# A change to a kernel

A Trainium2 kernel in Tile for eight cores. Each change is traced through the code before it is run; then its result is given, and at the end why.

## The inputs

From the reference program:

~~~python
D_MODEL = 2048
BATCH = 1
SEQ = 512
DEPTH = 1
MIX_WIDTH = D_MODEL
CONV_CH = MIX_WIDTH // 2
CONV_GROUPS = 8
CONV_K = 31
GDN_HEAD_DIM = 128
GDN_V_HEADS = (MIX_WIDTH // 2) // GDN_HEAD_DIM
GDN_QK_HEADS = GDN_V_HEADS // 2
GDN_K_WIDTH = GDN_QK_HEADS * GDN_HEAD_DIM
GDN_V_WIDTH = GDN_V_HEADS * GDN_HEAD_DIM
SHORT_CONV_K = 4
CHUNK = 64
D_FF = ((8 * D_MODEL // 3 + 255) // 256) * 256
FFN_CONV_K = 3
EPS = 1e-6
IN_WIDTH = 2 * CONV_CH + 2 * GDN_K_WIDTH + 2 * GDN_V_WIDTH + 2 * GDN_V_HEADS
kernel_name = "hymba_style_conformer_conv_gated_deltanet_convffn"
_drawn_inputs = setup_float32
def setup_float32(seed: int = 0) -> dict:
    key = jax.random.key(0)
    ks = jax.random.split(key, 24)
    L = DEPTH
    def nrm(k, shape, scale):
        return jax.random.normal(k, shape, jnp.float32) * scale
    dt = jnp.exp(jax.random.uniform(ks[10], (L, GDN_V_HEADS), jnp.float32,
                                    np.log(1e-3).astype(np.float32), np.log(1e-1).astype(np.float32)))
    return {
        "x": nrm(ks[0], (BATCH, SEQ, D_MODEL), 1.0),
        "mix_norm_g": 1.0 + nrm(ks[1], (L, D_MODEL), 0.02),
        "w_in": nrm(ks[2], (L, D_MODEL, IN_WIDTH), D_MODEL ** -0.5),
        "conv_dw_w": nrm(ks[3], (L, CONV_K, CONV_CH), CONV_K ** -0.5),
        "conv_dw_b": nrm(ks[4], (L, CONV_CH), 0.02),
        "conv_ln_g": 1.0 + nrm(ks[5], (L, CONV_CH), 0.02),
        "conv_ln_b": nrm(ks[6], (L, CONV_CH), 0.02),
        "conv_pw_w": nrm(ks[7], (L, CONV_CH, CONV_CH), CONV_CH ** -0.5),
        "conv_pw_b": nrm(ks[8], (L, CONV_CH), 0.02),
        "gdn_conv_w": nrm(ks[9], (L, SHORT_CONV_K, 2 * GDN_K_WIDTH + GDN_V_WIDTH), SHORT_CONV_K ** -0.5),
        "gdn_a_log": jnp.log(jax.random.uniform(ks[11], (L, GDN_V_HEADS), jnp.float32, 1.0, 16.0)),
        "gdn_dt_bias": dt + jnp.log(-jnp.expm1(-dt)),
        "gdn_norm_g": 1.0 + nrm(ks[12], (L, GDN_HEAD_DIM), 0.02),
        "w_out": nrm(ks[13], (L, MIX_WIDTH, D_MODEL), MIX_WIDTH ** -0.5),
        "ffn_norm_g": 1.0 + nrm(ks[14], (L, D_MODEL), 0.02),
        "w_up": nrm(ks[15], (L, D_MODEL, 2 * D_FF), D_MODEL ** -0.5),
        "ffn_conv_w": nrm(ks[16], (L, FFN_CONV_K, D_FF), FFN_CONV_K ** -0.5),
        "ffn_conv_b": nrm(ks[17], (L, D_FF), 0.02),
        "w_down": nrm(ks[18], (L, D_FF, D_MODEL), D_FF ** -0.5),
        "final_norm_g": 1.0 + nrm(ks[19], (D_MODEL,), 0.02),
    }
def setup_float32(seed=0):
    import zlib
    import numpy as np
    out = dict(_drawn_inputs(seed))
    spreads = {}
    factors = {'mix_norm_g': 3.407,
     'conv_dw_b': 19.443,
     'conv_ln_g': 44.416,
     'conv_ln_b': 52.816,
     'conv_pw_b': 35.264,
     'gdn_norm_g': 7.378,
     'ffn_norm_g': 11.71,
     'ffn_conv_b': 16.857,
     'final_norm_g': 8.491}
    for name, (base, spread) in spreads.items():
        noise = np.random.default_rng([zlib.crc32(name.encode()), seed]).standard_normal(out[name].shape)
        drawn = base * np.exp(spread * noise) if base else spread * noise
        out[name] = __import__('jax').numpy.asarray(drawn.astype(out[name].dtype))
    for name, factor in factors.items():
        out[name] = (out[name] * factor).astype(out[name].dtype)
    return out
def setup_inputs():
    return {k: jnp.asarray(v).astype(jnp.bfloat16) for k, v in setup_float32(0).items()}
~~~

## The kernel

This version passes the check below. Parts that the changes do not touch are left out, as marked.

~~~python
from concourse import mybir
import concourse.bass as bass
BF = mybir.dt.bfloat16
F32 = mybir.dt.float32
I32 = mybir.dt.int32
ALU = mybir.AluOpType
ACTF = mybir.ActivationFunctionType
GRP = [list(range(8))]
EPS = 1e-6
AX8 = ("core_a", "core_b", "hbm")
def input_shard_spec():
    return {
        "ffn_norm_g": (None, AX8),
        "conv_dw_w": (None, None, AX8),
        "conv_dw_b": (None, AX8),
        "conv_ln_g": (None, AX8),
        "conv_ln_b": (None, AX8),
        "conv_pw_w": (None, None, AX8),
        "conv_pw_b": (None, AX8),
        "w_out": (None, None, AX8),
        "ffn_conv_w": (None, None, AX8),
        "ffn_conv_b": (None, AX8),
        "w_down": (None, AX8, None),
    }
def kernel(tc, ins, outs):
    nc = tc.nc
    out = outs[0]
    PE, DVE, ACT, POOL, SP = nc.tensor, nc.vector, nc.scalar, nc.gpsimd, nc.sync
    with tc.sbuf_pool(name="keep", bufs=1) as kp, tc.psum_pool(name="ps", bufs=1) as pp:
        mix_cm = tc.sbuf_pool(name="mix", bufs=1)
        mp = mix_cm.__enter__()
        def T(shape, dt=BF, name=None, pool=None, tag=None, bufs=None):
            kw = {}
            if tag is not None:
                kw["tag"] = tag
            if bufs is not None:
                kw["bufs"] = bufs
            return (pool or mp).tile(shape, dt, name=name, **kw)
        def PS(shape, dt=F32, name=None, tag="ps", bufs=4):
            return pp.tile(shape, dt, name=name, tag=tag, bufs=bufs)
        epst = T([128, 1], F32, name="epst", pool=kp)
        DVE.memset(epst[:], EPS)
        def rsqrt(dst, src, scale):
            n = dst.shape[0]
            ACT.activation(dst, src, ACTF.Ln, scale=scale, bias=epst[0:n])
            ACT.activation(dst, dst, ACTF.Exp, scale=-0.5)
        x = T([128, 4, 4, 512], name="x")
        xsrc = ins["x"][0].rearrange("(t p) (c d) -> p t c d", p=128, c=4)
        wkq = T([128, 16, 2, 128], name="wkq", tag="w0")
        win = ins["w_in"][0]
        pid = SP.partition_id()
        hp = pid // 2
        def ld_w(dst, off):
            SP.dma_start(out=dst, in_=win[:, off].rearrange("(k p) c -> p k c", p=128))
        prm1 = T([16, 128], name="prm1")
        ACT.dma_start(out=prm1[:], in_=ins["mix_norm_g"][0].rearrange("(r c) -> r c", c=128))
        for c in range(4):
            SP.dma_start(out=x[:, :, c, :], in_=xsrc[:, :, c, :])
            rows = slice(c * 512, (c + 1) * 512)
            SP.dma_start(out=wkq[:, 4 * c:4 * c + 4, 0, :],
                         in_=win[rows, bass.ds(hp * 128 + 2560, 128)].rearrange("(k p) c -> p k c", p=128))
            SP.dma_start(out=wkq[:, 4 * c:4 * c + 4, 1, :],
                         in_=win[rows, bass.ds(hp * 128 + 2048, 128)].rearrange("(k p) c -> p k c", p=128))
        wba = T([128, 16, 16], name="wba")
        ACT.dma_start(out=wba[:], in_=win[:, 5120:5136].rearrange("(k p) c -> p k c", p=128))
        prm2 = T([96, 128], name="prm2")
        POOL.memset(prm2[:], 0.0)
        pidg = ACT.partition_id()
        hpg = pidg // 2
        ACT.dma_start(out=prm2[0:31, :], in_=ins["conv_dw_w"][0])
        for i, nm in enumerate(["conv_dw_b", "conv_ln_g", "conv_ln_b", "conv_pw_b"]):
            ACT.dma_start(out=prm2[31 + i:32 + i, :], in_=ins[nm][:, :])
        ACT.dma_start(out=prm2[35:36, :], in_=ins["gdn_norm_g"][:, :])
        gw = ins["gdn_conv_w"][0]
        ACT.dma_start(out=prm2[36:40, :], in_=gw[:, bass.ds(hpg * 128, 128)])
        ACT.dma_start(out=prm2[40:44, :], in_=gw[:, bass.ds(hpg * 128 + 512, 128)])
        ACT.dma_start(out=prm2[44:48, :], in_=gw[:, bass.ds(pidg * 128 + 1024, 128)])
        ACT.dma_start(out=prm2[48:50, :], in_=ins["ffn_norm_g"][0].rearrange("(r c) -> r c", c=128))
        for w in range(3):
            ACT.dma_start(out=prm2[50 + 5 * w:55 + 5 * w, :],
                          in_=ins["ffn_conv_w"][0, w, 0:640].rearrange("(r c) -> r c", c=128))
        ACT.dma_start(out=prm2[65:70, :], in_=ins["ffn_conv_b"][0, 0:640].rearrange("(r c) -> r c", c=128))
        ACT.dma_start(out=prm2[70:73, 0:64], in_=ins["ffn_conv_w"][0, :, 640:704])
        ACT.dma_start(out=prm2[73:74, 0:64], in_=ins["ffn_conv_b"][:, 640:704])
        alog = T([128, 2, 8], name="alog")
        ACT.dma_start(out=alog[:, 0, :], in_=ins["gdn_a_log"][:, :].to_broadcast([128, 8]))
        ACT.dma_start(out=alog[:, 1, :], in_=ins["gdn_dt_bias"][:, :].to_broadcast([128, 8]))
        wag = T([128, 16, 2, 128], name="wag", tag="w1")
        ld_w(wag[:, :, 0, :], bass.ds(pid * 128, 128))
        ld_w(wag[:, :, 1, :], bass.ds(pid * 128 + 1024, 128))
        wvz = T([128, 16, 2, 128], name="wvz", tag="w2")
        ld_w(wvz[:, :, 0, :], bass.ds(pid * 128 + 3072, 128))
        ld_w(wvz[:, :, 1, :], bass.ds(pid * 128 + 4096, 128))
        xr = T([128, 4, 256], name="xr")
        SP.dma_start(out=xr[:], in_=ins["x"][0, :, bass.ds(pid * 256, 256)].rearrange("(t p) c -> p t c", p=128))
        wpw = T([128, 8, 128], name="wpw")
        SP.dma_start(out=wpw[:], in_=ins["conv_pw_w"][0].rearrange("(k p) c -> p k c", p=128))
        wo = T([128, 16, 256], name="wo", pool=kp)
        SP.dma_start(out=wo[:], in_=ins["w_out"][0].rearrange("(k p) c -> p k c", p=128))
        wup = T([128, 16, 2, 704], name="wup", pool=kp)
        for k in range(0, 16, 4):
            rows = slice(k * 128, (k + 4) * 128)
            for s in range(2):
                SP.dma_start(out=wup[:, k:k + 4, s, :],
                             in_=ins["w_up"][0, rows, bass.ds(pid * 704 + 5632 * s, 704)].rearrange(
                                 "(k p) c -> p k c", p=128))
        gfin = T([128, 256], name="gfin", pool=kp)
        for q in range(8):
            ACT.dma_start(out=gfin[q * 16:(q + 1) * 16, :],
                          in_=ins["final_norm_g"][q * 256:(q + 1) * 256].unsqueeze(0).to_broadcast([16, 256]))
        ii = T([128, 128], I32, name="ii")
        jj = T([128, 128], I32, name="jj")
        POOL.iota(ii[:], [[1, 128]], base=0, channel_multiplier=0)
        POOL.iota(jj[:], [[0, 128]], base=0, channel_multiplier=1)
        xo = T([128, 128], I32, name="xo")
        DVE.tensor_tensor(xo[:], ii[:], jj[:], ALU.bitwise_xor)
        iif = T([128, 128], F32, name="iif")
        jjf = T([128, 128], F32, name="jjf")
        xof = T([128, 128], F32, name="xof")
        DVE.tensor_copy(iif[:], ii[:])
        DVE.tensor_copy(jjf[:], jj[:])
        DVE.tensor_copy(xof[:], xo[:])
        identb = T([128, 128], name="identb", pool=kp)
        DVE.tensor_tensor(identb[:], iif[:], jjf[:], ALU.is_equal)
        identf = T([128, 128], F32, name="identf", pool=kp)
        DVE.tensor_tensor(identf[:], iif[:], jjf[:], ALU.is_equal)
        onesb = T([128, 128], name="onesb", pool=kp)
        DVE.memset(onesb[:], 1.0)
        onesf = T([128, 128], F32, name="onesf", pool=kp)
        DVE.memset(onesf[:], 1.0)
        uf = T([128, 128], F32, name="uf")
        DVE.tensor_tensor(uf[:], iif[:], jjf[:], ALU.is_ge)
        minc = T([128, 128], name="minc")
        DVE.tensor_tensor(minc[:], iif[:], jjf[:], ALU.is_ge)
        mstr = T([128, 128], name="mstr")
        DVE.tensor_tensor(mstr[:], jjf[:], iif[:], ALU.is_gt)
        yl = T([128, 128], F32, name="yl")
        DVE.tensor_tensor(yl[:], xof[:], mstr[:], ALU.mult)
# ... lines 139 to 144 left out
        cmat = T([128, 128], name="cmat")
        DVE.tensor_scalar(cmat[:], identf[:], -1.0 / 128, None, ALU.add)
        onesm = T([128, 128], name="onesm")
        DVE.memset(onesm[:], 1.0 / 128)
        bsum = T([128, 128], F32, name="bsum", pool=kp)
        xm = T([128, 128], I32, name="xm")
        DVE.tensor_scalar(xm[:], xo[:], 15, None, ALU.bitwise_and)
        xmf = T([128, 128], F32, name="xmf")
        DVE.tensor_copy(xmf[:], xm[:])
        DVE.tensor_scalar(bsum[:], xmf[:], 0.0, None, ALU.is_equal)
        pst = PS([128, 16], BF, name="pst")
        PE.transpose(pst[:], prm1[:], identb[0:16, 0:16])
        gmix = T([128, 16], F32, name="gmix")
        ACT.copy(gmix[:], pst[:])
        pst2 = PS([128, 96], BF, name="pst2")
        PE.transpose(pst2[:], prm2[:], identb[0:96, 0:96])
        prm = T([128, 96], F32, name="prm", pool=kp)
        DVE.tensor_copy(prm[:], pst2[:])
        def col(i):
            return prm[:, i:i + 1]
        dgk = T([128, 8, 128], name="dgk")
        for i in range(8):
            POOL.tensor_scalar(dgk[:, i, :], identb[:], col(36 + i), None, ALU.mult)
        dgw = T([128, 31, 128], name="dgw")
        wh = T([128, 31], F32, name="wh")
        DVE.tensor_scalar(wh[:], prm[:, 0:31], 0.5, None, ALU.mult)
        for i in range(31):
            POOL.tensor_scalar(dgw[:, i, :], identb[:], wh[:, i:i + 1], None, ALU.mult)
        dgv = T([128, 4, 128], name="dgv")
        for i in range(4):
            POOL.tensor_scalar(dgv[:, i, :], identb[:], col(44 + i), None, ALU.mult)
        xg = T([128, 16, 512], name="xg")
        ss = T([128, 4, 4], F32, name="ss")
        psk = PS([128, 512], name="psk", tag="acc", bufs=3)
        psq = PS([128, 512], name="psq", tag="acc", bufs=3)
        for c in range(4):
            for kk in range(4):
                k = 4 * c + kk
                px = PS([128, 4, 128], BF, name=f"px{k}")
                for t in range(4):
                    PE.transpose(px[:, t, :], x[:, t, c, kk * 128:(kk + 1) * 128], identb[:])
                if k % 2 == 0:
                    DVE.tensor_scalar(xg[:, k, :].rearrange("p (t f) -> p t f", t=4), px[:], gmix[:, k:k + 1], None, ALU.mult)
                else:
                    ACT.activation(xg[:, k, :].rearrange("p (t f) -> p t f", t=4), px[:], ACTF.Copy, scale=gmix[:, k:k + 1])
                PE.matmul(psk[:], wkq[:, k, 0, :], xg[:, k, :], start=(k == 0), stop=(k == 15))
                PE.matmul(psq[:], wkq[:, k, 1, :], xg[:, k, :], start=(k == 0), stop=(k == 15))
            for t in range(4):
                if t % 2 == 0:
                    junk = T([128, 512], name=f"junk{c}{t}", tag="junkd", bufs=2)
                    DVE.scalar_tensor_tensor(junk[:], x[:, t, c, :], 1.0, x[:, t, c, :], ALU.mult, ALU.mult,
                                             accum_out=ss[:, t, c:c + 1])
                else:
                    junk = T([128, 512], name=f"junk{c}{t}", tag="junka", bufs=2)
                    ACT.activation(junk[:], x[:, t, c, :], ACTF.Square, accum_out=ss[:, t, c:c + 1])
# ... lines 200 to 202 left out
        rsqrt(rst[:], sst[:], 1.0 / 2048)
        def row_bcast(dst_ps, colsrc):
            for c in range(4):
                dg = T([128, 128], F32, name="dgt", tag="dgt", bufs=4)
                DVE.tensor_scalar(dg[:], identf[:], colsrc(c), None, ALU.mult)
                PE.matmul(dst_ps[:, c * 128:(c + 1) * 128], onesf[:], dg[:], start=True, stop=True)
# ... lines 209 to 256 left out
        ef = T([128, 4, 4], F32, name="ef")
        ACT.activation(ef[:], fac[:], ACTF.Exp)
        eg = T([128, 512], name="eg")
        ACT.activation(eg[:], pgr[:], ACTF.Exp)
        dif = T([128, 512], F32, name="dif", tag="f32", bufs=5)
        for c in range(4):
# ... lines 263 to 265 left out
        dmx = T([128, 512], F32, name="dmx", tag="f32", bufs=5)
        DVE.tensor_scalar(dmx[:], dif[:], 0.0, None, ALU.max)
        dT = T([128, 4, 128], name="dT")
        ACT.activation(dT[:].rearrange("p c f -> p (c f)"), dmn[:], ACTF.Exp)
        dB = T([128, 4, 128], name="dB")
        for c in range(4):
            ACT.activation(dB[:, c, :], dmx[:, c * 128:(c + 1) * 128], ACTF.Exp, scale=-1.0, bias=lnb[:, c:c + 1])
        DVE.tensor_tensor(dT[:], dT[:], minc[:].unsqueeze(1).to_broadcast([128, 4, 128]), ALU.mult)
        def short_conv(psrc, dg, nm):
            buf = T([128, 515], name=f"cb{nm}")
            DVE.memset(buf[:, 0:3], 0.0)
            DVE.tensor_tensor(buf[:, 3:515], psrc[:], rsb[:], ALU.mult)
            pc = PS([128, 512], name=f"pc{nm}")
            for j in range(4):
                PE.matmul(pc[:], dg(j), buf[:, j:j + 512], start=(j == 0), stop=(j == 3))
            s = T([128, 512], name=f"s{nm}")
            ACT.activation(s[:], pc[:], ACTF.Silu)
            return s
        def l2n(s, nm, scale):
            sq = T([128, 512], name=f"sq{nm}", tag="SQ", bufs=2)
            DVE.tensor_tensor(sq[:], s[:], s[:], ALU.mult)
            pn = PS([128, 512], name=f"pn{nm}")
            PE.matmul(pn[:], onesb[:], sq[:], start=True, stop=True)
            r = T([128, 512], F32, name=f"r{nm}", tag="f32", bufs=5)
            rsqrt(r[:], pn[:], 1.0)
            n = T([128, 4, 128], name=f"n{nm}")
            DVE.scalar_tensor_tensor(n[:].rearrange("p c f -> p (c f)"), s[:], scale, r[:], ALU.mult, ALU.mult)
            return n
        ks = short_conv(psk, lambda j: dgk[:, 4 + j, :], "k")
        qs = short_conv(psq, lambda j: dgk[:, j, :], "q")
        kn = l2n(ks, "k", 1.0)
        qn = l2n(qs, "q", 128.0 ** -0.5)
        pkk = PS([128, 4, 128], name="pkk")
        for c in range(4):
            PE.matmul(pkk[:, c, :], kn[:, c, :], kn[:, c, :], start=True, stop=True)
        lb = T([128, 4, 128], name="lb")
        DVE.tensor_tensor(lb[:], pkk[:], dB[:], ALU.mult)
# ... lines 303 to 341 left out
        DVE.tensor_tensor(qg[:].rearrange("p c f -> p (c f)"), qn[:].rearrange("p c f -> p (c f)"), eg[:], ALU.mult)
        pkt = PS([128, 4, 128], BF, name="pkt")
        for c in range(4):
            PE.transpose(pkt[:, c, :], kn[:, c, :], identb[:])
        kbg = T([128, 4, 128], name="kbg")
        kd = T([128, 4, 128], name="kd")
        for c in range(4):
            DVE.tensor_scalar(kbg[:, c, :], pkt[:, c, :], ef[:, 1, c:c + 1], None, ALU.mult)
            ACT.activation(kd[:, c, :], pkt[:, c, :], ACTF.Copy, scale=ef[:, 2, c:c + 1])
        def proj(w, s, nm):
            p = PS([128, 512], name=f"pj{nm}", tag="acc", bufs=3)
            for k in range(16):
                PE.matmul(p[:], w[:, k, s, :], xg[:, k, :], start=(k == 0), stop=(k == 15))
            return p
        pa = proj(wag, 0, "a")
        av = T([128, 512], name="av")
        DVE.tensor_tensor(av[:], pa[:], rsb[:], ALU.mult)
        pg = proj(wag, 1, "g")
        ag = T([128, 512], name="ag")
        DVE.tensor_tensor(ag[:], pg[:], rsb[:], ALU.mult)
        th = T([128, 512], name="th")
        ACT.activation(th[:], ag[:], ACTF.Tanh, scale=0.5)
        ub = T([128, 542], name="ub")
        DVE.memset(ub[:, 0:30], 0.0)
        DVE.scalar_tensor_tensor(ub[:, 30:542], th[:], 1.0, av[:], ALU.add, ALU.mult)
        pu = PS([128, 512], name="pu", tag="acc", bufs=3)
        for j in range(31):
            PE.matmul(pu[:], dgw[:, j, :], ub[:, j:j + 512], start=(j == 0), stop=(j == 30))
        uv = T([128, 512], name="uv")
        ACT.activation(uv[:], pu[:], ACTF.Identity, bias=col(31))
        pcn = PS([128, 512], name="pcn")
        PE.matmul(pcn[:], cmat[:], uv[:], start=True, stop=True)
        sqc = T([128, 512], name="sqc", tag="SQ", bufs=2)
        ACT.activation(sqc[:], pcn[:], ACTF.Square)
        pvr = PS([128, 512], name="pvr")
        PE.matmul(pvr[:], onesm[:], sqc[:], start=True, stop=True)
        rl = T([128, 512], F32, name="rl", tag="f32", bufs=5)
        rsqrt(rl[:], pvr[:], 1.0)
        un = T([128, 512], F32, name="un", tag="f32", bufs=5)
        DVE.tensor_tensor(un[:], pcn[:], rl[:], ALU.mult)
        umine = T([128, 512], name="umine")
        ACT.activation(umine[:], un[:], ACTF.Silu, scale=col(32), bias=col(33))
        uall = T([128, 8, 512], name="uall", tag="w0")
        def gather(dst, src, pat, stream):
            with tc.collective(replica_groups=GRP, shared_outs=[d[:] for d in dst], sems=1, stream=stream) as cc:
                inc = 0
                for d, s, p in zip(dst, src, pat):
                    inc += cc.remote_dma_broadcast_einops(d[:], s[:], remote_sem=cc.sems[0], repeat=p)
                cc.wait_inc(cc.sems[0], inc, acquire=[d[:] for d in dst])
        gather([uall], [umine], ["R p f -> S p R f"], "u")
        pv = proj(wvz, 0, "v")
        vs = short_conv(pv, lambda j: dgv[:, j, :], "v")
        pvt = PS([128, 4, 128], BF, name="pvt")
        for c in range(4):
            PE.transpose(pvt[:, c, :], vs[:, c * 128:(c + 1) * 128], identb[:])
        vb = T([128, 4, 128], name="vb")
        for c in range(4):
            DVE.tensor_scalar(vb[:, c, :], pvt[:, c, :], ef[:, 0, c:c + 1], None, ALU.mult)
        pz = proj(wvz, 1, "z")
        zz = T([128, 512], name="zz")
        DVE.tensor_tensor(zz[:], pz[:], rsb[:], ALU.mult)
        zs = T([128, 512], name="zs")
        ACT.activation(zs[:], zz[:], ACTF.Silu)
        pw_ = PS([128, 4, 128], name="pw_")
        for c in range(4):
            PE.matmul(pw_[:, c, :], tt[:, c, :], kbg[:, c, :], start=True, stop=True)
        wt = T([128, 4, 128], name="wt")
        ACT.copy(wt[:], pw_[:])
        pwT = PS([128, 4, 128], name="pwT")
        for c in range(4):
            PE.matmul(pwT[:, c, :], kbg[:, c, :], tt[:, c, :], start=True, stop=True)
        nwT = T([128, 4, 128], name="nwT")
        DVE.tensor_scalar(nwT[:], pwT[:], -1.0, None, ALU.mult)
        pu2 = PS([128, 4, 128], name="pu2")
        for c in range(4):
            PE.matmul(pu2[:, c, :], tt[:, c, :], vb[:, c, :], start=True, stop=True)
        uu = T([128, 4, 128], name="uu")
        ACT.copy(uu[:], pu2[:])
        pA = PS([128, 3, 128], name="pA")
        for c in range(3):
            PE.matmul(pA[:, c, :], wt[:, c, :], kd[:, c, :], start=True, stop=True)
        aT = T([128, 3, 128], name="aT")
        for c in range(1, 3):
# ... lines 425 to 465 left out
        for h in range(2):
            tk = slice(h * 256, (h + 1) * 256)
            p1 = PS([128, 2, 256], name=f"p1{h}", tag="acc", bufs=3)
            for m in range(2):
                for t in range(2):
                    PE.matmul(p1[:, m, t * 128:(t + 1) * 128], xr[:, 2 * h + t, m * 128:(m + 1) * 128], identb[:],
                              start=(t == 0), stop=False, skip_group_check=True)
                for k in range(8):
                    PE.matmul(p1[:, m, :], wo[:, k, m * 128:(m + 1) * 128], aall[:, k, tk], start=False, stop=False,
                              skip_group_check=True)
                for k in range(8):
                    PE.matmul(p1[:, m, :], wo[:, 8 + k, m * 128:(m + 1) * 128], oall[:, k, tk], start=False,
                              stop=(k == 7), skip_group_check=True)
            p1s.append(p1)
        mix_cm.__exit__(None, None, None)
        late_cm = tc.sbuf_pool(name="late", bufs=1, reuse_waits="tile")
        lp = late_cm.__enter__()
        wdn = T([128, 6, 2048], name="wdn", pool=lp)
        SP.dma_start(out=wdn[:, 0:3, :], in_=ins["w_down"][0, 0:384, :].rearrange("(k p) c -> p k c", p=128))
        SP.dma_start(out=wdn[:, 3:5, :], in_=ins["w_down"][0, 384:640, :].rearrange("(k p) c -> p k c", p=128))
        SP.dma_start(out=wdn[0:64, 5, :], in_=ins["w_down"][0, 640:704, :])
        for h in range(2):
            p1 = p1s[h]
            xgm = T([128, 2, 256], name=f"xgm{h}", pool=lp)
            for m in range(2):
                DVE.tensor_scalar(xgm[:, m, :], p1[:, m, :], col(48 + m), None, ALU.mult)
            sqx = T([128, 2, 256], name=f"sqx{h}", pool=lp)
            ACT.activation(sqx[:], p1[:], ACTF.Square)
            pss = PS([1, 256], name=f"pss{h}")
            for m in range(2):
                PE.matmul(pss[:], onesb[:, 0:1], sqx[:, m, :], start=(m == 0), stop=(m == 1))
            ssm = T([1, 256], F32, name=f"ssm{h}", pool=lp)
            DVE.tensor_copy(ssm[:], pss[:])
            xgh = T([128, 8, 512], name=f"xgh{h}", pool=lp)
            ssh = T([8, 256], F32, name=f"ssh{h}", pool=lp)
            with tc.collective(replica_groups=GRP, shared_outs=[xgh[:], ssh[:]], sems=1, stream=f"x{h}") as cc:
                inc = cc.remote_dma_broadcast_einops(xgh[:], xgm[:].rearrange("p m t -> p (m t)"), remote_sem=cc.sems[0],
                                                     repeat="R p f -> S p R f")
                inc += cc.remote_dma_broadcast_einops(ssh[:], ssm[:], remote_sem=cc.sems[0], repeat="R p t -> S (R p) t")
                cc.wait_inc(cc.sems[0], inc, acquire=[xgh[:], ssh[:]])
            x1g.append(xgh)
            ssr.append(ssh)
            xb = T([128, 2, 256], name=f"xb{h}", pool=lp)
            DVE.tensor_copy(xb[:], p1[:])
            pxt = PS([128, 2, 256], BF, name=f"pxt{h}")
            for t in range(2):
                for m in range(2):
                    PE.transpose(pxt[:, t, m * 128:(m + 1) * 128], xb[:, m, t * 128:(t + 1) * 128], identb[:])
            xrow = T([128, 2, 256], name=f"xrow{h}", pool=lp)
            ACT.copy(xrow[:], pxt[:])
            xrs = T([128, 2, 256], name=f"xrs{h}", pool=lp)
            with tc.collective(replica_groups=GRP, shared_outs=[xrs[:]], sems=1, stream=f"r{h}") as cc:
                inc = cc.remote_dma_broadcast_einops(xrs[:], xrow[:], remote_sem=cc.sems[0],
                                                     rearrange="R (S j) t f -> S (R j) t f")
                cc.wait_inc(cc.sems[0], inc, acquire=[xrs[:]])
            xres.append(xrs)
        act = T([128, 6, 512], name="act", pool=lp)
        gus = [T([128, 2, 514], name=f"gu{m}", pool=lp) for m in range(6)]
        for m in range(6):
            DVE.memset(gus[m][:, 0, 0:2], 0.0)
        rs2 = []
        for h in range(2):
            pr2 = PS([128, 256], name=f"pr2{h}")
            PE.matmul(pr2[:], onesf[0:8, :], ssr[h][:], start=True, stop=True)
            r2 = T([128, 256], F32, name=f"r2{h}", pool=lp)
            rsqrt(r2[:], pr2[:], 1.0 / 2048)
            rs2.append(r2)
        def up(h, m):
            M = 128 if m < 5 else 64
            pgu = PS([128, 2, 256], name=f"pgu{h}{m}", tag="acc", bufs=3)
            for s in range(2):
                for k in range(16):
                    PE.matmul(pgu[0:M, s, :], wup[:, k, s, m * 128:m * 128 + M], x1g[h][:, k // 2, (k % 2) * 256:(k % 2 + 1) * 256],
                              start=(k == 0), stop=(k == 15), skip_group_check=True)
            gu = gus[m]
            o = h * 256
            DVE.tensor_tensor(gu[0:M, :, 2 + o:258 + o], pgu[0:M], rs2[h][0:M].unsqueeze(1).to_broadcast([M, 2, 256]), ALU.mult)
            if m < 5:
                ws = [prm[0:M, 50 + 5 * w + m:51 + 5 * w + m] for w in range(3)]
                bb = prm[0:M, 65 + m:66 + m]
            else:
                ws = [prm[0:M, 70 + w:71 + w] for w in range(3)]
                bb = prm[0:M, 73:74]
            c1 = T([128, 256], name=f"c1{h}{m}", pool=lp, tag="c1", bufs=2)
            c2 = T([128, 256], name=f"c2{h}{m}", pool=lp, tag="c2", bufs=2)
            DVE.tensor_scalar(c1[0:M], gu[0:M, 0, o:o + 256], ws[0], bb, ALU.mult, ALU.add)
            DVE.scalar_tensor_tensor(c2[0:M], gu[0:M, 0, o + 1:o + 257], ws[1], c1[0:M], ALU.mult, ALU.add)
            c3 = T([128, 256], name=f"c3{h}{m}", pool=lp, tag="c3", bufs=2)
            DVE.scalar_tensor_tensor(c3[0:M], gu[0:M, 0, o + 2:o + 258], ws[2], c2[0:M], ALU.mult, ALU.add)
            sl = T([128, 256], name=f"sl{h}{m}", pool=lp, tag="sl", bufs=2)
            ACT.activation(sl[0:M], c3[0:M], ACTF.Silu)
            DVE.tensor_tensor(act[0:M, m, o:o + 256], sl[0:M], gu[0:M, 1, 2 + o:258 + o], ALU.mult)
        def down(t):
            part = T([128, 2048], name=f"part{t}", pool=lp, tag="part", bufs=2)
            for cc4 in range(4):
                cs = slice(cc4 * 512, (cc4 + 1) * 512)
                pd = PS([128, 512], name=f"pd{t}{cc4}", tag="acc", bufs=3)
                for k in range(6):
                    M = 128 if k < 5 else 64
                    PE.matmul(pd[:], act[0:M, k, t * 128:(t + 1) * 128], wdn[0:M, k, cs], start=(k == 0), stop=(k == 5))
                if cc4 % 2 == 0:
                    ACT.copy(part[:, cs], pd[:])
                else:
                    DVE.tensor_copy(part[:, cs], pd[:])
            red = T([128, 256], name=f"red{t}", pool=lp)
            with tc.collective(replica_groups=GRP, shared_outs=[red[:]], shared_ins=[part[:]], sems=1, stream=f"s{t}") as cc:
                inc = cc.remote_dma_broadcast_einops(red[:], part[:], remote_sem=cc.sems[0],
                                                     reduce="R (S j) (q f) -> S (q j) f", sizes=dict(q=8), op=ALU.add)
                cc.wait_inc(cc.sems[0], inc, acquire=[red[:]], acquire_for_writing=[part[:]])
            return red
        def final(t, red):
            y = T([128, 256], F32, name=f"y{t}", pool=lp, tag="y", bufs=2)
            DVE.tensor_tensor(y[:], red[:], xres[t // 2][:, t % 2, :], ALU.add)
            jk = T([128, 256], name=f"jk{t}", pool=lp, tag="jk", bufs=2)
            sy = T([128, 1], F32, name=f"sy{t}", pool=lp, tag="sy", bufs=2)
# ... lines 581 to 608 left out
~~~

## The check

Each version is built for the chip and then run in the instruction-level simulator with its race detector on. The run must end, and the outputs must be finite and agree with the reference within bounds. A version can fail by a data race, a semaphore race, a deadlock, NaN or inf, wrong values, a read of memory that it has not written, or a refusal by the build. The simulator fills memory that was never written with NaN and refuses most reads of bytes that still belong to an earlier tile. Tile gives a tile its slot at its first write; tiles of one tag take their slots in the order in which the code first writes them, while other ready work may be reordered; a deadlock over slots is found when the kernel is built.

## Change 1, to the kernel above

~~~diff
--- before.py
+++ after.py
@@ -38,6 +38,7 @@
             return (pool or mp).tile(shape, dt, name=name, **kw)
         def PS(shape, dt=F32, name=None, tag="ps", bufs=4):
             return pp.tile(shape, dt, name=name, tag=tag, bufs=bufs)
+        ACT.preload_act_table_set("natural_log_exp_and_others")
         epst = T([128, 1], F32, name="epst", pool=kp)
         DVE.memset(epst[:], EPS)
         def rsqrt(dst, src, scale):
@@ -53,7 +54,7 @@
         def ld_w(dst, off):
             SP.dma_start(out=dst, in_=win[:, off].rearrange("(k p) c -> p k c", p=128))
         prm1 = T([16, 128], name="prm1")
-        ACT.dma_start(out=prm1[:], in_=ins["mix_norm_g"][0].rearrange("(r c) -> r c", c=128))
+        POOL.dma_start(out=prm1[:], in_=ins["mix_norm_g"][0].rearrange("(r c) -> r c", c=128))
         for c in range(4):
             SP.dma_start(out=x[:, :, c, :], in_=xsrc[:, :, c, :])
             rows = slice(c * 512, (c + 1) * 512)
@@ -62,29 +63,22 @@
             SP.dma_start(out=wkq[:, 4 * c:4 * c + 4, 1, :],
                          in_=win[rows, bass.ds(hp * 128 + 2048, 128)].rearrange("(k p) c -> p k c", p=128))
         wba = T([128, 16, 16], name="wba")
-        ACT.dma_start(out=wba[:], in_=win[:, 5120:5136].rearrange("(k p) c -> p k c", p=128))
-        prm2 = T([96, 128], name="prm2")
-        POOL.memset(prm2[:], 0.0)
-        pidg = ACT.partition_id()
+        SP.dma_start(out=wba[:], in_=win[:, 5120:5136].rearrange("(k p) c -> p k c", p=128))
+        prm2 = T([48, 128], name="prm2")
+        pidg = POOL.partition_id()
         hpg = pidg // 2
-        ACT.dma_start(out=prm2[0:31, :], in_=ins["conv_dw_w"][0])
+        gw = ins["gdn_conv_w"][0]
+        POOL.dma_start(out=prm2[40:44, :], in_=gw[:, bass.ds(hpg * 128 + 512, 128)])
+        POOL.dma_start(out=prm2[36:40, :], in_=gw[:, bass.ds(hpg * 128, 128)])
+        POOL.dma_start(out=prm2[0:31, :], in_=ins["conv_dw_w"][0])
+        POOL.dma_start(out=prm2[44:48, :], in_=gw[:, bass.ds(pidg * 128 + 1024, 128)])
         for i, nm in enumerate(["conv_dw_b", "conv_ln_g", "conv_ln_b", "conv_pw_b"]):
-            ACT.dma_start(out=prm2[31 + i:32 + i, :], in_=ins[nm][:, :])
-        ACT.dma_start(out=prm2[35:36, :], in_=ins["gdn_norm_g"][:, :])
-        gw = ins["gdn_conv_w"][0]
-        ACT.dma_start(out=prm2[36:40, :], in_=gw[:, bass.ds(hpg * 128, 128)])
-        ACT.dma_start(out=prm2[40:44, :], in_=gw[:, bass.ds(hpg * 128 + 512, 128)])
-        ACT.dma_start(out=prm2[44:48, :], in_=gw[:, bass.ds(pidg * 128 + 1024, 128)])
-        ACT.dma_start(out=prm2[48:50, :], in_=ins["ffn_norm_g"][0].rearrange("(r c) -> r c", c=128))
-        for w in range(3):
-            ACT.dma_start(out=prm2[50 + 5 * w:55 + 5 * w, :],
-                          in_=ins["ffn_conv_w"][0, w, 0:640].rearrange("(r c) -> r c", c=128))
-        ACT.dma_start(out=prm2[65:70, :], in_=ins["ffn_conv_b"][0, 0:640].rearrange("(r c) -> r c", c=128))
-        ACT.dma_start(out=prm2[70:73, 0:64], in_=ins["ffn_conv_w"][0, :, 640:704])
-        ACT.dma_start(out=prm2[73:74, 0:64], in_=ins["ffn_conv_b"][:, 640:704])
+            POOL.dma_start(out=prm2[31 + i:32 + i, :], in_=ins[nm][:, :])
+        POOL.dma_start(out=prm2[35:36, :], in_=ins["gdn_norm_g"][:, :])
         alog = T([128, 2, 8], name="alog")
-        ACT.dma_start(out=alog[:, 0, :], in_=ins["gdn_a_log"][:, :].to_broadcast([128, 8]))
-        ACT.dma_start(out=alog[:, 1, :], in_=ins["gdn_dt_bias"][:, :].to_broadcast([128, 8]))
+        POOL.dma_start(out=alog[:, 0, :], in_=ins["gdn_a_log"][:, :].to_broadcast([128, 8]))
+        POOL.dma_start(out=alog[:, 1, :], in_=ins["gdn_dt_bias"][:, :].to_broadcast([128, 8]))
+        prm3 = T([26, 128], name="prm3")
         wag = T([128, 16, 2, 128], name="wag", tag="w1")
         ld_w(wag[:, :, 0, :], bass.ds(pid * 128, 128))
         ld_w(wag[:, :, 1, :], bass.ds(pid * 128 + 1024, 128))
@@ -104,10 +98,16 @@
                 SP.dma_start(out=wup[:, k:k + 4, s, :],
                              in_=ins["w_up"][0, rows, bass.ds(pid * 704 + 5632 * s, 704)].rearrange(
                                  "(k p) c -> p k c", p=128))
-        gfin = T([128, 256], name="gfin", pool=kp)
-        for q in range(8):
-            ACT.dma_start(out=gfin[q * 16:(q + 1) * 16, :],
-                          in_=ins["final_norm_g"][q * 256:(q + 1) * 256].unsqueeze(0).to_broadcast([16, 256]))
+        POOL.memset(prm3[:], 0.0)
+        SP.dma_start(out=prm3[0:2, :], in_=ins["ffn_norm_g"][0].rearrange("(r c) -> r c", c=128))
+        for w in range(3):
+            SP.dma_start(out=prm3[2 + 5 * w:7 + 5 * w, :],
+                         in_=ins["ffn_conv_w"][0, w, 0:640].rearrange("(r c) -> r c", c=128))
+        SP.dma_start(out=prm3[17:22, :], in_=ins["ffn_conv_b"][0, 0:640].rearrange("(r c) -> r c", c=128))
+        SP.dma_start(out=prm3[22:25, 0:64], in_=ins["ffn_conv_w"][0, :, 640:704])
+        SP.dma_start(out=prm3[25:26, 0:64], in_=ins["ffn_conv_b"][:, 640:704])
+        g8 = T([8, 256], name="g8")
+        SP.dma_start(out=g8[:], in_=ins["final_norm_g"][:].rearrange("(q f) -> q f", q=8))
         ii = T([128, 128], I32, name="ii")
         jj = T([128, 128], I32, name="jj")
         POOL.iota(ii[:], [[1, 128]], base=0, channel_multiplier=0)
@@ -152,27 +152,29 @@
         xmf = T([128, 128], F32, name="xmf")
         DVE.tensor_copy(xmf[:], xm[:])
         DVE.tensor_scalar(bsum[:], xmf[:], 0.0, None, ALU.is_equal)
+        selq = T([128, 128], name="selq")
+        DVE.tensor_scalar(xm[:], ii[:], 4, None, ALU.logical_shift_right)
+        DVE.tensor_copy(xmf[:], xm[:])
+        DVE.tensor_tensor(selq[:], xmf[:], jjf[:], ALU.is_equal)
         pst = PS([128, 16], BF, name="pst")
         PE.transpose(pst[:], prm1[:], identb[0:16, 0:16])
         gmix = T([128, 16], F32, name="gmix")
         ACT.copy(gmix[:], pst[:])
-        pst2 = PS([128, 96], BF, name="pst2")
-        PE.transpose(pst2[:], prm2[:], identb[0:96, 0:96])
-        prm = T([128, 96], F32, name="prm", pool=kp)
+        pst2 = PS([128, 48], BF, name="pst2")
+        PE.transpose(pst2[:], prm2[:], identb[0:48, 0:48])
+        prm = T([128, 48], F32, name="prm", pool=kp)
         DVE.tensor_copy(prm[:], pst2[:])
         def col(i):
             return prm[:, i:i + 1]
         dgk = T([128, 8, 128], name="dgk")
-        for i in range(8):
-            POOL.tensor_scalar(dgk[:, i, :], identb[:], col(36 + i), None, ALU.mult)
+        for i in (4, 5, 6, 7, 0, 1, 2, 3):
+            DVE.tensor_scalar(dgk[:, i, :], identb[:], col(36 + i), None, ALU.mult)
         dgw = T([128, 31, 128], name="dgw")
-        wh = T([128, 31], F32, name="wh")
-        DVE.tensor_scalar(wh[:], prm[:, 0:31], 0.5, None, ALU.mult)
         for i in range(31):
-            POOL.tensor_scalar(dgw[:, i, :], identb[:], wh[:, i:i + 1], None, ALU.mult)
+            (POOL if i % 4 == 3 else DVE).tensor_scalar(dgw[:, i, :], identb[:], col(i), None, ALU.mult)
         dgv = T([128, 4, 128], name="dgv")
         for i in range(4):
-            POOL.tensor_scalar(dgv[:, i, :], identb[:], col(44 + i), None, ALU.mult)
+            DVE.tensor_scalar(dgv[:, i, :], identb[:], col(44 + i), None, ALU.mult)
         xg = T([128, 16, 512], name="xg")
         ss = T([128, 4, 4], F32, name="ss")
         psk = PS([128, 512], name="psk", tag="acc", bufs=3)
@@ -271,6 +273,15 @@
         for c in range(4):
             ACT.activation(dB[:, c, :], dmx[:, c * 128:(c + 1) * 128], ACTF.Exp, scale=-1.0, bias=lnb[:, c:c + 1])
         DVE.tensor_tensor(dT[:], dT[:], minc[:].unsqueeze(1).to_broadcast([128, 4, 128]), ALU.mult)
+        def sigm(src, nm):
+            y = T([128, 512], name=f"y{nm}", tag="YC", bufs=2)
+            DVE.tensor_scalar(y[:], src, -43.0, None, ALU.max)
+            e = T([128, 512], F32, name=f"e{nm}", tag="f32", bufs=5)
+            ACT.activation(e[:], y[:], ACTF.Exp, scale=-1.0)
+            ACT.activation(e[:], e[:], ACTF.Ln, bias=1.0)
+            g = T([128, 512], name=f"g{nm}", tag="SG", bufs=3)
+            ACT.activation(g[:], e[:], ACTF.Exp, scale=-1.0)
+            return g
         def short_conv(psrc, dg, nm):
             buf = T([128, 515], name=f"cb{nm}")
             DVE.memset(buf[:, 0:3], 0.0)
@@ -279,7 +290,7 @@
             for j in range(4):
                 PE.matmul(pc[:], dg(j), buf[:, j:j + 512], start=(j == 0), stop=(j == 3))
             s = T([128, 512], name=f"s{nm}")
-            ACT.activation(s[:], pc[:], ACTF.Silu)
+            DVE.tensor_tensor(s[:], pc[:], sigm(pc[:], nm)[:], ALU.mult)
             return s
         def l2n(s, nm, scale):
             sq = T([128, 512], name=f"sq{nm}", tag="SQ", bufs=2)
@@ -359,11 +370,10 @@
         pg = proj(wag, 1, "g")
         ag = T([128, 512], name="ag")
         DVE.tensor_tensor(ag[:], pg[:], rsb[:], ALU.mult)
-        th = T([128, 512], name="th")
-        ACT.activation(th[:], ag[:], ACTF.Tanh, scale=0.5)
+        th = sigm(ag[:], "a")
         ub = T([128, 542], name="ub")
         DVE.memset(ub[:, 0:30], 0.0)
-        DVE.scalar_tensor_tensor(ub[:, 30:542], th[:], 1.0, av[:], ALU.add, ALU.mult)
+        DVE.tensor_tensor(ub[:, 30:542], th[:], av[:], ALU.mult)
         pu = PS([128, 512], name="pu", tag="acc", bufs=3)
         for j in range(31):
             PE.matmul(pu[:], dgw[:, j, :], ub[:, j:j + 512], start=(j == 0), stop=(j == 30))
@@ -379,8 +389,9 @@
         rsqrt(rl[:], pvr[:], 1.0)
         un = T([128, 512], F32, name="un", tag="f32", bufs=5)
         DVE.tensor_tensor(un[:], pcn[:], rl[:], ALU.mult)
+        DVE.tensor_scalar(un[:], un[:], col(32), col(33), ALU.mult, ALU.add)
         umine = T([128, 512], name="umine")
-        ACT.activation(umine[:], un[:], ACTF.Silu, scale=col(32), bias=col(33))
+        DVE.tensor_tensor(umine[:], un[:], sigm(un[:], "u")[:], ALU.mult)
         uall = T([128, 8, 512], name="uall", tag="w0")
         def gather(dst, src, pat, stream):
             with tc.collective(replica_groups=GRP, shared_outs=[d[:] for d in dst], sems=1, stream=stream) as cc:
@@ -401,7 +412,15 @@
         zz = T([128, 512], name="zz")
         DVE.tensor_tensor(zz[:], pz[:], rsb[:], ALU.mult)
         zs = T([128, 512], name="zs")
-        ACT.activation(zs[:], zz[:], ACTF.Silu)
+        DVE.tensor_tensor(zs[:], zz[:], sigm(zz[:], "z")[:], ALU.mult)
+        pst3 = PS([128, 26], BF, name="pst3")
+        PE.transpose(pst3[:], prm3[:], identb[0:26, 0:26])
+        prf = T([128, 26], F32, name="prf", pool=kp)
+        DVE.tensor_copy(prf[:], pst3[:])
+        pgf = PS([128, 256], name="pgf")
+        PE.matmul(pgf[:], selq[0:8, :], g8[:], start=True, stop=True)
+        gfin = T([128, 256], name="gfin", pool=kp)
+        ACT.copy(gfin[:], pgf[:])
         pw_ = PS([128, 4, 128], name="pw_")
         for c in range(4):
             PE.matmul(pw_[:, c, :], tt[:, c, :], kbg[:, c, :], start=True, stop=True)
@@ -480,15 +499,11 @@
         mix_cm.__exit__(None, None, None)
         late_cm = tc.sbuf_pool(name="late", bufs=1, reuse_waits="tile")
         lp = late_cm.__enter__()
-        wdn = T([128, 6, 2048], name="wdn", pool=lp)
-        SP.dma_start(out=wdn[:, 0:3, :], in_=ins["w_down"][0, 0:384, :].rearrange("(k p) c -> p k c", p=128))
-        SP.dma_start(out=wdn[:, 3:5, :], in_=ins["w_down"][0, 384:640, :].rearrange("(k p) c -> p k c", p=128))
-        SP.dma_start(out=wdn[0:64, 5, :], in_=ins["w_down"][0, 640:704, :])
         for h in range(2):
             p1 = p1s[h]
             xgm = T([128, 2, 256], name=f"xgm{h}", pool=lp)
             for m in range(2):
-                DVE.tensor_scalar(xgm[:, m, :], p1[:, m, :], col(48 + m), None, ALU.mult)
+                DVE.tensor_scalar(xgm[:, m, :], p1[:, m, :], prf[:, m:m + 1], None, ALU.mult)
             sqx = T([128, 2, 256], name=f"sqx{h}", pool=lp)
             ACT.activation(sqx[:], p1[:], ACTF.Square)
             pss = PS([1, 256], name=f"pss{h}")
@@ -512,13 +527,20 @@
                 for m in range(2):
                     PE.transpose(pxt[:, t, m * 128:(m + 1) * 128], xb[:, m, t * 128:(t + 1) * 128], identb[:])
             xrow = T([128, 2, 256], name=f"xrow{h}", pool=lp)
-            ACT.copy(xrow[:], pxt[:])
+            gate = ACT.copy(xrow[:], pxt[:])
             xrs = T([128, 2, 256], name=f"xrs{h}", pool=lp)
             with tc.collective(replica_groups=GRP, shared_outs=[xrs[:]], sems=1, stream=f"r{h}") as cc:
                 inc = cc.remote_dma_broadcast_einops(xrs[:], xrow[:], remote_sem=cc.sems[0],
                                                      rearrange="R (S j) t f -> S (R j) t f")
                 cc.wait_inc(cc.sems[0], inc, acquire=[xrs[:]])
             xres.append(xrs)
+        wdn = T([128, 6, 2048], name="wdn", pool=lp)
+        for ks_, src in (((slice(0, 128), slice(0, 3)), ins["w_down"][0, 0:384, :].rearrange("(k p) c -> p k c", p=128)),
+                         ((slice(0, 128), slice(3, 5)), ins["w_down"][0, 384:640, :].rearrange("(k p) c -> p k c", p=128)),
+                         ((slice(0, 64), 5), ins["w_down"][0, 640:704, :])):
+            wd = SP.dma_start(out=wdn[ks_[0], ks_[1], :], in_=src)
+            tc.add_manual_dep(wd.ins, gate.ins.name, mybir.DependencyInfo(mybir.DependencyClass.Sync, mybir.DependencyReason.DATA),
+                              reason="keep the queues free for the exchanges")
         act = T([128, 6, 512], name="act", pool=lp)
         gus = [T([128, 2, 514], name=f"gu{m}", pool=lp) for m in range(6)]
         for m in range(6):
@@ -541,20 +563,27 @@
             o = h * 256
             DVE.tensor_tensor(gu[0:M, :, 2 + o:258 + o], pgu[0:M], rs2[h][0:M].unsqueeze(1).to_broadcast([M, 2, 256]), ALU.mult)
             if m < 5:
-                ws = [prm[0:M, 50 + 5 * w + m:51 + 5 * w + m] for w in range(3)]
-                bb = prm[0:M, 65 + m:66 + m]
+                ws = [prf[0:M, 2 + 5 * w + m:3 + 5 * w + m] for w in range(3)]
+                bb = prf[0:M, 17 + m:18 + m]
             else:
-                ws = [prm[0:M, 70 + w:71 + w] for w in range(3)]
-                bb = prm[0:M, 73:74]
+                ws = [prf[0:M, 22 + w:23 + w] for w in range(3)]
+                bb = prf[0:M, 25:26]
             c1 = T([128, 256], name=f"c1{h}{m}", pool=lp, tag="c1", bufs=2)
             c2 = T([128, 256], name=f"c2{h}{m}", pool=lp, tag="c2", bufs=2)
             DVE.tensor_scalar(c1[0:M], gu[0:M, 0, o:o + 256], ws[0], bb, ALU.mult, ALU.add)
             DVE.scalar_tensor_tensor(c2[0:M], gu[0:M, 0, o + 1:o + 257], ws[1], c1[0:M], ALU.mult, ALU.add)
             c3 = T([128, 256], name=f"c3{h}{m}", pool=lp, tag="c3", bufs=2)
             DVE.scalar_tensor_tensor(c3[0:M], gu[0:M, 0, o + 2:o + 258], ws[2], c2[0:M], ALU.mult, ALU.add)
+            e = T([128, 256], F32, name=f"fe{h}{m}", pool=lp, tag="fe", bufs=2)
+            c5 = T([128, 256], name=f"c5{h}{m}", pool=lp, tag="c5", bufs=2)
+            DVE.tensor_scalar(c5[0:M], c3[0:M], -43.0, None, ALU.max)
+            ACT.activation(e[0:M], c5[0:M], ACTF.Exp, scale=-1.0)
+            ACT.activation(e[0:M], e[0:M], ACTF.Ln, bias=1.0)
             sl = T([128, 256], name=f"sl{h}{m}", pool=lp, tag="sl", bufs=2)
-            ACT.activation(sl[0:M], c3[0:M], ACTF.Silu)
-            DVE.tensor_tensor(act[0:M, m, o:o + 256], sl[0:M], gu[0:M, 1, 2 + o:258 + o], ALU.mult)
+            ACT.activation(sl[0:M], e[0:M], ACTF.Exp, scale=-1.0)
+            c4 = T([128, 256], name=f"c4{h}{m}", pool=lp, tag="c4", bufs=2)
+            DVE.tensor_tensor(c4[0:M], c3[0:M], gu[0:M, 1, 2 + o:258 + o], ALU.mult)
+            DVE.tensor_tensor(act[0:M, m, o:o + 256], sl[0:M], c4[0:M], ALU.mult)
         def down(t):
             part = T([128, 2048], name=f"part{t}", pool=lp, tag="part", bufs=2)
             for cc4 in range(4):
~~~

### Trace

1. Hunks in order.
 - An ACT table preload for `natural_log_exp_and_others` goes in front.
 - The `prm1`, `prm2` and `alog` loads move from ACT to POOL, and `wba` to SP. `prm2` shrinks to 48 rows and loses its memset.
 - New `prm3` [26,128] and `g8` [8,256] come in on SP; `prm3` gets a POOL memset. The eight `gfin` DMAs go.
 - `selq` is built by reusing `xm` and `xmf`. `prm` becomes [128,48]. `dgk` and `dgv` move to DVE, and `dgw` is split between POOL and DVE without the 0.5.
 - `sigm` adds tags YC (2) and SG (3) and takes slots of tag f32 (5). It replaces Silu in `short_conv`, `umine` and `zs`, and Tanh in the gate.
 - `pst3`/`prf` and `pgf`/`gfin` are added in tag ps.
 - `wdn` moves after the exchange loop with a manual dependency on `gate`.
 - `up` uses `prf`, new tags fe, c5 and c4, and a sigmoid from Exp and Ln.

2. Is every byte of `prm2` written, now that the memset is gone? Rows 0..30 come from `prm2[0:31, :]`. Rows 31, 32, 33 and 34 come from the loop with i = 0..3. Row 35 is `gdn_norm_g`, then 36:40, 40:44 and 44:48. All 48 rows are covered at width 128, so the transpose with `identb[0:48, 0:48]` reads no unwritten byte. The register behind `bass.ds(hpg * 128 ...)` is now POOL's, and all DMAs using `hpg` and `pidg` are issued from POOL.

3. Is `prm3` complete? `POOL.memset(prm3[:], 0.0)` precedes the DMAs in code. Rows 0:2 hold the norm, w = 0, 1, 2 give 2:7, 7:12, 12:17, the bias is 17:22, the tails are 22:25 and 25:26. Columns 64..127 of rows 22..25 keep the memset's zeros. Memset and DMA overlap on one tile, which Tile orders as a write after write.

4. Do the moved indices match? Old 50 + 5w + m becomes 2 + 5w + m: the offset is 48 throughout. Old 65 becomes 17, 70 becomes 22, 73 becomes 25, and `col(48 + m)` becomes `prf[:, m:m + 1]`. For m = 5, w = 2 the read is column 24, with bias at 25, the last of 26. No printed `col` call exceeds 47: the largest is `col(44 + i)` with i = 3. Hidden lines could call `col`, but that is not guessed at.

5. Does `gfin` keep its rows? `ii` has channel_multiplier 0, so `ii` is the column; `jj` is the partition. `selq[p, i]` is 1 where i >> 4 equals p. The matmul `selq[0:8, :]` against `g8` gives row i = `g8[i // 16]`: row 0 takes q = 0, row 79 takes q = 4, row 127 takes q = 7. The removed DMAs filled `q * 16:(q + 1) * 16` from the same 256 values. The product with 1 and 0 is exact in fp32, then returns to bf16. The operands are both bf16 at partition 0; the output is 256 fp32, 1 KiB, inside one bank.

6. Does reusing `xm` and `xmf` spoil `bsum`? The order is and-15, copy, `bsum`, then shift, copy, `selq`. All are DVE instructions on tracked tiles, so the second write of `xmf` waits for the read by `bsum`. The shift acts on int32, with int32 output, as the and did. No other use of `xm` is printed.

7. Was the 0.5 accounted for? Before, the input was (tanh(a/2) + 1) * v = 2 sigmoid(a) v, and the taps were halved. Now the input is sigmoid(a) v and the taps are `col(i)`. The products are equal. `dgw` has 31 slices; i = 3, 7, ..., 27 go to POOL, the rest to DVE. These are disjoint writes, all to SBUF, reading `prm` in SBUF; POOL touches no PSUM.

8. Is `sigm` finite and right? y = max(x, -43), so exp(-y) is at most about 4.7e18, finite in fp32. Ln(1 + e) is at most about 43, and exp(-43) is about 2e-19. For large positive x, e becomes 0, Ln gives 0 and the result is 1. At x = 0: ln 2, then 0.5. The factor 44 on `conv_ln_g` makes `un` reach beyond 100 either way; at -130 the clamp gives -130 * 2e-19, which is nothing beside the outputs. At +130, y is rounded to bf16 but only feeds a saturated sigmoid. Rounding y costs about |y| / 512 relative in the negative tail, where the value itself is small. The stated ULP errors of Exp are far below a bf16 step. The upper end of Ln's domain is not stated by the Trainium skill; 4.7e18 lies below 2^63, so a table to 2^64 would cover it. This stays a small residual.

9. Are operands legal? `DVE.tensor_tensor(s[:], pc[:], sigm(pc[:], nm)[:], ALU.mult)` has one PSUM input and one SBUF input; the Trainium skill's PSUM page allows at most one from PSUM. `un` in place takes two fp32 pointer scalars, `col(32)` and `col(33)`, of one dtype as the Vector page requires. The immediate `bias=1.0` is a form the engine has. Whether the builder offers it for 1.0 without a tile, and the preload call, is not settled by printed lines.

10. Can the tags deadlock? In f32 the tightest printed new spot is `rl`, `un`, `eu`: `rl` is last read by `un`'s first write, before `eu` is wanted, so two or three of five slots are live. For k: `ek` ends when `gk` is written, `eq` likewise, then `rk`, `rq`. SG: `gk` is freed by `sk`, `gq` by `sq`'s source `s`, `ga` by `ub`; the fourth, `gu`, needs `gk`'s slot, long free. YC is freed by the first Exp. ps tiles `pc` now live until the DVE product, which needs only ACT and SBUF tags, not another PSUM slot. `pst3` and `pgf` are each read by one copy right away. In `up`, fe, c5, c4 and c3 each end within the same call. No cycle is found.

11. Does the FFN sigmoid equal Silu? `sl` is the sigmoid, `c4` = c3 * up, and `act` = `sl` * `c4`. For m = 5 all operands use `[0:64]`, so unwritten rows 64..127 are not read; `down` also reads only 64 rows there.

12. Does `wdn` wait safely? `gate` after the loop is the h = 1 copy into `xrow`. That copy needs `pxt`, `xb` and `p1`, none of which needs `wdn`. The DMAs follow it in code order, and `wdn`'s first reader is `down`, later. SP may hold there, but the exchanges were traced before it. The three pieces cover k = 0..2, 3..4 and 64 rows of 5, exactly what `down` reads.

13. Space: mix gains YC 2048, SG 3072, `selq` 256, `prm3` 256, `g8` 512 and drops `th` 1024 and `wh` 124, about 5 KiB net. `keep` roughly breaks even. The visible tiles of keep and mix stay below 190 KiB of the 208 KiB; hidden tiles keep the total from being formed. `late` is well smaller than mix.

14. The arithmetic, rows, slots and waits all close. The riskiest new read is `prm2` without its memset, closed by the coverage of rows 0..47 ending in `prm2[44:48, :]`. What remains is builder acceptance, and space in hidden lines. The forecast is a pass.

Verdict before the run: it passes the check (chance of passing: 80 in 100).

### Result

The version passed the check.

## Why change 1 passed

A near version produced NaN or inf:

~~~text
concourse.bass_interp.WorkerFailure: Worker process crashed during simulation: 1 (exit code 1), 2 (exit code 1), 3 (exit code 1), 4 (exit code 1), 5 (exit code 1), 6 (exit code 1), 7 (exit code 1), 8 (exit code 1)
Worker 1 raised bass_rust.NonfiniteError: dt.float32@un_932_set:[[512, 128], [1, 512]]_acted has 1626 nonfinite elements, 2.4810791015625%
(The other workers' errors are in this exception's `raised`, and on stderr.)
~~~

From that version to this one:

~~~diff
--- before.py
+++ after.py
@@ -274,7 +274,9 @@
             ACT.activation(dB[:, c, :], dmx[:, c * 128:(c + 1) * 128], ACTF.Exp, scale=-1.0, bias=lnb[:, c:c + 1])
         DVE.tensor_tensor(dT[:], dT[:], minc[:].unsqueeze(1).to_broadcast([128, 4, 128]), ALU.mult)
-        def sigm(src, nm, scale=1.0, bias=0.0):
+        def sigm(src, nm):
+            y = T([128, 512], name=f"y{nm}", tag="YC", bufs=2)
+            DVE.tensor_scalar(y[:], src, -43.0, None, ALU.max)
             e = T([128, 512], F32, name=f"e{nm}", tag="f32", bufs=5)
-            ACT.activation(e[:], src, ACTF.Exp, scale=-1.0)
+            ACT.activation(e[:], y[:], ACTF.Exp, scale=-1.0)
             ACT.activation(e[:], e[:], ACTF.Ln, bias=1.0)
             g = T([128, 512], name=f"g{nm}", tag="SG", bufs=3)
@@ -574,5 +576,7 @@
             DVE.scalar_tensor_tensor(c3[0:M], gu[0:M, 0, o + 2:o + 258], ws[2], c2[0:M], ALU.mult, ALU.add)
             e = T([128, 256], F32, name=f"fe{h}{m}", pool=lp, tag="fe", bufs=2)
-            ACT.activation(e[0:M], c3[0:M], ACTF.Exp, scale=-1.0)
+            c5 = T([128, 256], name=f"c5{h}{m}", pool=lp, tag="c5", bufs=2)
+            DVE.tensor_scalar(c5[0:M], c3[0:M], -43.0, None, ALU.max)
+            ACT.activation(e[0:M], c5[0:M], ACTF.Exp, scale=-1.0)
             ACT.activation(e[0:M], e[0:M], ACTF.Ln, bias=1.0)
             sl = T([128, 256], name=f"sl{h}{m}", pool=lp, tag="sl", bufs=2)
~~~

The place most likely to break is the rebuilt sigmoid. Exp(-x) overflows fp32 once x falls below about -88.7, and `umine` feeds it `un` after `col(32)`, a `conv_ln_g` drawn near 1 and scaled by 44.416. Normalised values near two standard deviations below zero therefore reach the limit.

The line that keeps it right is `DVE.tensor_scalar(y[:], src, -43.0, None, ALU.max)`. Exp then peaks at about 4.7e18, Ln gives at most about 43, and the last Exp stays finite.

The near version ran `ACT.activation(e[:], src, ACTF.Exp, scale=-1.0)` on the raw value. Its message counts 1626 nonfinite elements of 512 x 128, or 2.48%. A normal value of spread 44.4 passes -88.7 about 2.3% of the time, so Exp overflow fits; a limit near -44 would give about 16%. The message names `un_932` with the suffix `_acted`. The arithmetic makes `un` finite, and `un` is still to be read when `e` is written, so the two cannot hold one slot of tag `f32`; the name fits the value that Exp makes from `un`, though the message does not spell that out.

The rule is fp32 range, from the code and the drawn inputs; the check stops on inf even though Exp(-inf) would return 0, as the Trainium skill's ScalarE page gives for that special value.

The trace in hindsight. The forecast was right. Step 8 decided it: it took the factor 44 on `conv_ln_g`, saw `un` pass 100 either way, and bounded Exp by the -43 clamp. Recounted: exp(43) is about 4.7e18, below 2^63; the mix growth is 6144 less 1148 before padding, or about 5 KiB; `prm2` has all 48 rows written. Step 8 left Ln's upper domain open, step 9 the builder's acceptance of `bias=1.0` and the preload, and steps 4 and 13 rested on left-out lines. The pass settles these for the build and the simulator; Ln's accuracy at the top of that range on the chip is not run.

To carry over. When a library Silu or Tanh is replaced by Exp and Ln, bound the Exp argument with the real scale of the inputs, and check each intermediate for overflow even where the final result would be finite.
